# A change to a kernel

A Trainium2 kernel in raw Bass. Each change is traced through the code before it is run; then its result is given, and at the end why.

## The inputs

From the reference program:

~~~python
D_MODEL = 1024
BATCH = 1
SEQ = 256
DEPTH = 1
CHUNK = 64
HEAD_DIM = 64
N_RWKV_HEADS = 8
N_FOX_HEADS = 8
D_RWKV = N_RWKV_HEADS * HEAD_DIM
D_FOX = N_FOX_HEADS * HEAD_DIM
D_MIX = D_RWKV + D_FOX
DECAY_LORA = 64
AAA_LORA = 64
GATE_LORA = 128
R_OFF = 0
K_OFF = D_RWKV
V_OFF = 2 * D_RWKV
WD_OFF = 3 * D_RWKV
AD_OFF = WD_OFF + DECAY_LORA
GD_OFF = AD_OFF + AAA_LORA
RWKV_COLS = GD_OFF + GATE_LORA
FOX_COLS = 4 * D_FOX + N_FOX_HEADS
D_IN = RWKV_COLS + FOX_COLS
Q_BLOCK = 128
N_EXPERTS = 32
TOP_K = 4
D_EXPERT = D_MODEL
SWIGLU_ALPHA = 1.702
SWIGLU_LIMIT = 7.0
EXPERT_BLOCK = 256
NORM_EPS = 1e-6
GN_EPS = 64e-5
N_MOD = 6
kernel_name = 'hybrid_rwkv7_fox_moe_adaln_block'
_drawn_inputs = setup_inputs
def setup_inputs(seed: int = 0):
    key = jax.random.key(seed)
    ks = jax.random.split(key, 32)
    f32 = jnp.float32
    L = DEPTH
    nrm = lambda k, shape, s: jax.random.normal(k, shape, f32) * s
    gain = lambda k, shape: 1.0 + 0.05 * jax.random.normal(k, shape, f32)
    return {
        'x': nrm(ks[0], (BATCH, SEQ, D_MODEL), 1.0),
        'c': nrm(ks[1], (BATCH, D_MODEL), 1.0),
        'w_ada': nrm(ks[2], (L, D_MODEL, N_MOD * D_MODEL), D_MODEL ** -0.5),
        'b_ada': nrm(ks[3], (L, N_MOD * D_MODEL), 0.02),
        'norm1_g': gain(ks[4], (L, D_MODEL)),
        'w_in': nrm(ks[5], (L, D_MODEL, D_IN), D_MODEL ** -0.5),
        'mu_shift': jax.random.uniform(ks[6], (L, RWKV_COLS), f32),
        'w0': jax.random.uniform(ks[7], (L, D_RWKV), f32, -6.0, -1.0),
        'w2': nrm(ks[8], (L, DECAY_LORA, D_RWKV), 0.5 * DECAY_LORA ** -0.5),
        'a0': nrm(ks[9], (L, D_RWKV), 0.5),
        'a2': nrm(ks[10], (L, AAA_LORA, D_RWKV), AAA_LORA ** -0.5),
        'g2': nrm(ks[11], (L, GATE_LORA, D_RWKV), GATE_LORA ** -0.5),
        'k_k': 0.85 + nrm(ks[12], (L, D_RWKV), 0.05),
        'k_a': gain(ks[13], (L, D_RWKV)),
        'r_k': nrm(ks[14], (L, N_RWKV_HEADS, HEAD_DIM), 0.1),
        'gn_w': gain(ks[15], (L, D_RWKV)),
        'gn_b': nrm(ks[16], (L, D_RWKV), 0.02),
        'b_f': jax.random.uniform(ks[17], (L, N_FOX_HEADS), f32, 1.0, 5.0),
        'q_norm_g': gain(ks[18], (L, HEAD_DIM)),
        'k_norm_g': gain(ks[19], (L, HEAD_DIM)),
        'o_norm_g': gain(ks[20], (L, HEAD_DIM)),
        'w_out': nrm(ks[21], (L, D_MIX, D_MODEL), D_MIX ** -0.5),
        'norm2_g': gain(ks[22], (L, D_MODEL)),
        'w_router': nrm(ks[23], (L, D_MODEL, N_EXPERTS), D_MODEL ** -0.5),
        'b_router': nrm(ks[24], (L, N_EXPERTS), 0.01),
        'w_gate_up': nrm(ks[25], (L, N_EXPERTS, D_MODEL, 2 * D_EXPERT), D_MODEL ** -0.5),
        'b_gate_up': nrm(ks[26], (L, N_EXPERTS, 2 * D_EXPERT), 0.02),
        'w_down': nrm(ks[27], (L, N_EXPERTS, D_EXPERT, D_MODEL), D_EXPERT ** -0.5),
        'b_down': nrm(ks[28], (L, N_EXPERTS, D_MODEL), 0.02),
        'final_g': gain(ks[29], (D_MODEL,)),
    }
def setup_inputs(seed=0):
    import zlib
    import numpy as np
    out = dict(_drawn_inputs(seed))
    spreads = {}
    factors = {'gn_w': 2.972,
     'gn_b': 4.077,
     'q_norm_g': 4.365,
     'k_norm_g': 4.3,
     'b_router': 3.106,
     'b_gate_up': 6.822,
     'b_down': 8.0}
    for name, (base, spread) in spreads.items():
        noise = np.random.default_rng([zlib.crc32(name.encode()), seed]).standard_normal(out[name].shape)
        drawn = base * np.exp(spread * noise) if base else spread * noise
        out[name] = jnp.asarray(drawn.astype(out[name].dtype))
    for name, factor in factors.items():
        out[name] = (out[name] * factor).astype(out[name].dtype)
    return out
~~~

## The kernel

This version passes the check below. Parts that the changes do not touch are left out, as marked.

~~~python
import concourse.bass as bass
from concourse import mybir
from contextlib import ExitStack
F32 = mybir.dt.float32
F32R = mybir.dt.float32r
I32 = mybir.dt.int32
I8 = mybir.dt.int8
U32 = mybir.dt.uint32
ALU = mybir.AluOpType
ACT = mybir.ActivationFunctionType
AX = mybir.AxisListType
P = 128
D = 1024
KT = D // P
T = 256
TT = T // P
HD = 64
NH = 8
NF = NH * HD // P
NC = 512
RT = 14
INT = 31
NU = NH * TT
# ... lines 24 to 47 left out
def build(nc, x, c, w_ada, b_ada, norm1_g, w_in, mu_shift, w0, w2, a0, a2, g2, k_k, k_a, r_k, gn_w,
# ... lines 49 to 51 left out
    with ctx:
        sems = {}
        def S(name):
            if name not in sems:
                sems[name] = ctx.enter_context(nc.semaphore(name))
            return sems[name]
# ... lines 58 to 87 left out
        evac = moe("evac", [P, 3, NC])
# ... lines 89 to 97 left out
        def at_slot(n, name, shape, dt=F32, off=0):
            return place(name, shape, dt, base + n * SLOT + off)[0]
# ... lines 100 to 112 left out
        LR = at_slot(4, "LR", [P, NU, 4, P])
# ... lines 114 to 122 left out
        fvt = at_slot(16, "fvt", [P, TT, NH * HD])
# ... lines 124 to 134 left out
        R0 = at_slot(21, "R0", [P, NF, P])
# ... lines 136 to 144 left out
        fsq = at_slot(24, "fsq", [P, NF, T])
# ... lines 146 to 154 left out
        fz = tail("fz", [NH, T])
        ncum = tail("ncum", [NH, T])
# ... lines 157 to 162 left out
        ss = tail("ss", [P, 2])
        rs = tail("rs", [P, 2])
        bfc = tail("bfc", [NH, 1])
        nmid = tail("nmid", [P, NF, TT])
        rmax = tail("rmax", [P, 2, 2])
        rsum = tail("rsum", [P, 2, 2])
        rinv = tail("rinv", [P, 2, 2])
        TMV = at_slot(0, "TMV", [P, TT, NC])
        TA = at_slot(2, "TA", [P, NC], off=2048)
        MV = at_slot(1, "MV", [P, TT, NC])
        QT = at_slot(2, "QT", [P, NF, P])
        Z1 = at_slot(3, "Z1", [P, NF, HD])
        ysq = at_slot(22, "ysq", [P, NF, T])
        yrs = at_slot(23, "yrs", [P, NF, T])
        yT = at_slot(24, "yT", [P, NF, T])
        x1 = at_slot(4, "x1", [P, TT, D])
        gate1 = at_slot(6, "gate1", [P, D])
        shift2 = at_slot(7, "shift2", [P, D])
        scale2 = at_slot(8, "scale2", [P, D])
        n2g = at_slot(9, "n2g", [P, D])
        h2 = at_slot(10, "h2", [P, TT, D])
        h2T = at_slot(12, "h2T", [P, KT, T])
        bgu = at_slot(14, "bgu", [NE, 2 * D])
        wr = at_slot(0, "wr", [P, KT, NE])
        bdn = at_slot(1, "bdn", [NE, D])
        rt = Region(base + 2 * SLOT)
        brt = rt("brt", [P, NE])
        logits = rt("logits", [P, TT, NE])
        top8 = rt("top8", [P, TT, 8])
# ... lines 192 to 218 left out
        bank = [ctx.enter_context(nc.psum_tensor(f"bank{i}", [P, NC], F32)) for i in range(8)]
        def wview(w):
            return w.rearrange("(k p) n -> p k n", p=P)
        stream = [('ada', j) for j in range(4)]
        for j in range(NIN):
            stream += [('in', j), ('ada', 4 + j)]
# ... lines 225 to 231 left out
        def used(n):
            kind, j = stream[n]
            return {'ada': (S("ada_used"), j + 1), 'in': (S("p_mm"), min(4 * j + 4, INT)),
# ... lines 235 to 262 left out
        def tile_of(h):
            return h // 2, slice(HD * (h % 2), HD * (h % 2) + HD)
# ... lines 265 to 268 left out
        def _(sp):
            sp.dma_start(x_sb[:, :, :], x[0].rearrange("(t p) n -> p t n", p=P)).then_inc(S("x_in"), 16)
            for n, (kind, j) in enumerate(stream):
# ... lines 272 to 276 left out
                src = {'ada': w_ada, 'in': w_in, 'out': w_out}[kind][0]
# ... lines 278 to 304 left out
        def _(pool):
            made = [0]
            def step(ins):
                made[0] += 1
                ins.then_inc(S("pool_step"), 1)
                pool.wait_ge(S("pool_step"), made[0])
# ... lines 311 to 320 left out
            keep(blk[:, HD:P], [[0, HD]], -HD, 1)
            keep(blk[:, 0:HD], [[0, HD]], HD - 1, -1)
# ... lines 323 to 325 left out
            step(g.memset(causal[:, :], 0.0))
            keep(causal[:, :], [[-1, P]], 0, 1, ALU.is_ge, -1e30)
            step(g.memset(lev[:, :, :], 0))
            step(g.memset(levT[:, :, :], 0))
            for n, m in enumerate(LEVELS):
                nb = P // (2 * m)
                for t, half, lo_, hi_ in ((lev, 0, m, 2 * m - 1), (levT, 1, 0, m - 1)):
                    v = t[:, n, :].rearrange("p (b w) -> p b w", w=2 * m)[:, :, half * m:half * m + m]
                    step(g.memset(v, 1))
                    keep(v, [[-2 * m, nb], [0, m]], -lo_, 1)
# ... lines 336 to 348 stand in the diff
            for n, t in enumerate((gate1, shift2, scale2)):
                pool.dma_start(t[:, :], mod_d[n * D:(n + 1) * D].partition_broadcast(P))\
                    .then_inc(S("late_in"), 16)
            pool.dma_start(n2g[:, :], norm2_g[0].partition_broadcast(P)).then_inc(S("late_in"), 16)
            pool.dma_start(wr[:, :, :], wview(w_router[0])).then_inc(S("late2_in"), 16)
            pool.dma_start(bdn[:, :], b_down[0]).then_inc(S("late2_in"), 16)
            pool.dma_start(bgu[:, :], b_gate_up[0]).then_inc(S("late2_in"), 16)
            pool.dma_start(brt[:, :], b_router[0].partition_broadcast(P)).then_inc(S("late2_in"), 16)
            step(g.memset(stri[:, :], 1.0))
            keep(stri[:, :], [[1, P]], -1, -1)
            g.iota(iota_e[:, :], pattern=[[1, NE]], base=0, channel_multiplier=0,
# ... lines 360 to 393 left out
        def _(act_e):
# ... lines 395 to 406 left out
            for name, src in (('q_norm_g', q_norm_g), ('k_norm_g', k_norm_g), ('o_norm_g', o_norm_g)):
                for half in range(2):
                    act_e.dma_start(rowv[ROW[name]:ROW[name] + 1, HD * half:HD * half + HD], src)\
# ... lines 410 to 412 left out
            act_e.dma_start(lora_w[0:HD, :], w2[0]).then_inc(S("lora_in"), 16)
            act_e.dma_start(lora_w[HD:P, :], a2[0]).then_inc(S("lora_in"), 16)
# ... lines 415 to 422 left out
            a.activation(rs[:, :], ss[:, :], ACT.Sqrt).then_inc(S("rms_ready"), 1)
# ... lines 424 to 427 left out
                act_e.wait_ge(S("xnT"), k // 2 + 1)
                a.activation(hT[:, k, :], bank[k // 2][:, (k % 2) * T:(k % 2) * T + T], ACT.Identity,
                             bias=modc[:, k:k + 1], scale=modc[:, 8 + k:9 + k]).then_inc(S("hT_ready"), 1)
            def take_tile(m):
                act_e.wait_ge(S("p_mm"), m + 1)
                if m < RT:
                    i = a.activation(pz[:, m, 1:T + 1], bank[m % 4][:, 0:T], ACT.Copy)
                elif m < INT - 1:
                    i = a.activation(pf[:, m - RT, :], bank[m % 4][:, 0:T], ACT.Copy)
                else:
# ... lines 438 to 451 stand in the diff
                    m = 2 * (q % 2) + t
                    src = bank[5 + q % 3][:, t * T:(t + 1) * T]
                    if q < 2:
                        i = a.activation(logd[:, m, :], src, ACT.Sigmoid, bias=colof('w0', m))
                    elif q < 4:
                        i = a.activation(a_f[:, m, :], src, ACT.Sigmoid, bias=colof('a0', m))
# ... lines 458 to 465 stand in the diff
                act_e.wait_ge(S("kksum_mm"), t + 1)
                a.activation(e_b[:, 2 * t:2 * t + 2, :], bank[5 + t][:, :].rearrange("p (m t) -> p m t", m=2),
                             ACT.Sqrt).then_inc(S("kknorm"), 1)
            take_tile(22)
            take_tile(23)
            for m in (24, 25):
                take_tile(m)
            act_e.wait_ge(S("d1_ready"), 1)
            a.activation(e_a[:, :, :], dtmp[:, :, :], ACT.Exp).then_inc(S("exps"), 1)
            a.activation(e_b[:, :, :], dtmp[:, :, :], ACT.Exp, scale=-1.0).then_inc(S("exps"), 1)
            take_tile(26)
            take_tile(27)
            act_e.wait_ge(S("d2_ready"), 1)
            a.activation(e_a[:, :, :], dtmp[:, :, :], ACT.Exp).then_inc(S("exps"), 1)
            take_tile(28)
            take_tile(29)
            take_tile(30)
# ... lines 483 to 496 left out
            for n, (dst, src) in enumerate(((Vt[:, 0, :], bank[5]), (Vt[:, 1, :], bank[6]), (A0t[:, :], bank[7]),
                                            (Kbt[:, :], bank[0]), (nBbt[:, :], bank[1]))):
                act_e.wait_ge(S("tm_T"), n + 1)
# ... lines 500 to 505 left out
            for n in range(2):
                act_e.wait_ge(S("fms"), n + 1)
                a.activation(fsq[:, :, :], fsq[:, :, :], ACT.Sqrt).then_inc(S("frms"), 1)
# ... lines 509 to 515 left out
            for s in range(STEPS):
# ... lines 517 to 521 left out
                if s % 3 == 1:
                    h = s // 3
                    act_e.wait_ge(S("smax"), h + 1)
                    for t in range(TT):
                        cols = slice(0, P) if t == 0 else slice(P, 3 * P)
                        i = a.activation(pr[:, h % 2, cols], pr[:, h % 2, cols], ACT.Exp,
                                         bias=rmax[:, h % 2, t:t + 1], accum_out=rsum[:, h % 2, t:t + 1])
                    i.then_inc(S("sexp"), 1)
                if s and s % 3 == 0:
                    take_prT(s // 3 - 1)
            take_prT(NH - 1)
            act_e.wait_ge(S("o_mm"), NH)
            for t in range(2):
                a.activation(fsq[:, 2 * t:2 * t + 2, :], bank[2 + t][:, :].rearrange("p (m t) -> p m t", m=2),
                             ACT.Square).then_inc(S("osq"), 1)
            for n, (dst, b) in enumerate(((TMV[:, 0, :], 1), (TMV[:, 1, :], 4), (TA[:, :], 6))):
# ... lines 538 to 551 stand in the diff
            act_e.wait_ge(S("yms"), 1)
            a.activation(yrs[:, :, :], yrs[:, :, :], ACT.Sqrt).then_inc(S("yrms"), 1)
            for t in range(TT):
                act_e.wait_ge(S("x1_ready"), 3 + t)
                if t:
                    act_e.wait_ge(S("ss_ready"), TT + t)
                a.activation(x1q[:, :], x1[:, t, :], ACT.Square, accum_out=ss2[:, t:t + 1])\
                 .then_inc(S("ss_ready"), 1)
            act_e.wait_ge(S("ms_ready"), 2)
            a.activation(rs2[:, :], ss2[:, :], ACT.Sqrt).then_inc(S("rms_ready"), 1)
            for t in range(TT):
# ... lines 563 to 580 left out
            def take_acc(i, n):
# ... lines 582 to 589 left out
                a.activation(evac[:, n % 3, :], bank[ACC[n]][:, :], ACT.Copy).then_inc(S("acc_ev"), 1)
# ... lines 591 to 660 left out
            a.activation(rs3[:, :], ss3[:, :], ACT.Sqrt).then_inc(S("rms_ready"), 1)
        @block.vector
        def _(dve):
            v = nc.vector
            made = [0]
            def step(ins):
                made[0] += 1
                ins.then_inc(S("dve_step"), 1)
                dve.wait_ge(S("dve_step"), made[0])
            def ts(out_, in_, s1, s2, op0, op1=None):
                return v.tensor_scalar(out_, in_, s1, s2, op0, op1) if op1 is not None \
                    else v.tensor_scalar(out_, in_, s1, None, op0)
            def stt(out_, in0, s, in1, op0, op1):
                return v.scalar_tensor_tensor(out=out_, in0=in0, scalar=s, in1=in1, op0=op0, op1=op1)
# ... lines 675 to 679 left out
            step(ts(colof('q_norm_g'), colof('q_norm_g'), HD ** -0.5, None, ALU.mult))
            dve.wait_ge(S("ss_ready"), TT)
            ts(ss[:, :], ss[:, :], 1.0 / D, NORM_EPS, ALU.mult, ALU.add).then_inc(S("ms_ready"), 1)
            dve.wait_ge(S("rms_ready"), 1)
            step(v.reciprocal(rs[:, :], rs[:, :]))
            for t in range(TT):
                ts(x_sb[:, t, :], x_sb[:, t, :], rs[:, t:t + 1], None, ALU.mult).then_inc(S("xn_ready"), 1)
            dve.wait_ge(S("csig"), 1)
            step(tt(csil[:, :], csil[:, :], colof('c', 0, 8), ALU.mult))
            def ada(j):
                n = where[('ada', j)]
                dve.wait_ge(*loaded(n))
                if j >= 2:
                    dve.wait_ge(S("acc_used"), j - 1)
                o = acc[:, j % 2, :]
                for k in range(KT):
                    w = raw[:, slot_of(n), k, :]
                    i = stt(o, w, csil[:, k:k + 1], o, ALU.mult, ALU.add) if k \
                        else ts(o, w, csil[:, k:k + 1], None, ALU.mult)
                    if k < KT - 1:
                        step(i)
                    else:
                        i.then_inc(S("ada_used"), 1)
            for j in range(4):
                ada(j)
            dve.wait_ge(S("col_mm"), 1)
            step(tt(modc[:, :], bank[4][:, 0:16], colof('b_ada', 0, 16), ALU.add))
            stt(modc[:, 8:16], modc[:, 8:16], 1.0, colof('norm1_g', 0, 8), ALU.add, ALU.mult)\
                .then_inc(S("modc_ready"), 1)
            def shift(j):
                tiles = range(4 * j, min(4 * j + 4, RT))
                n = len(tiles)
                dve.wait_ge(S("p_ev"), tiles[-1] + 1)
                step(tt(dtmp[:, 0:n, :], pz[:, 4 * j:4 * j + n, 0:T], pz[:, 4 * j:4 * j + n, 1:T + 1],
                        ALU.subtract))
                dst = (r_f, k_f, v_f, lora)[j]
                for t, m in enumerate(tiles):
                    i = stt(dst[:, t, :], dtmp[:, t, :], colof('mu_shift', m), pz[:, m, 1:T + 1],
                            ALU.mult, ALU.add)
# ... lines 719 to 726 stand in the diff
            step(ts(logd[:, :, :], logd[:, :, :], -EXPM05, None, ALU.mult))
            for m in range(NF):
                i = ts(kk_f[:, m, :], k_f[:, m, :], colof('k_k', m), None, ALU.mult)
            step(i)
            tt(dtmp[:, :, :], kk_f[:, :, :], kk_f[:, :, :], ALU.mult).then_inc(S("kksq_ready"), 1)
            ada(9)
            dve.wait_ge(S("kknorm"), 2)
            step(ts(e_b[:, :, :], e_b[:, :, :], 1e-12, None, ALU.max))
            step(v.reciprocal(e_b[:, :, :], e_b[:, :, :]))
            step(tt(kk_f[:, :, :], kk_f[:, :, :], e_b[:, :, :], ALU.mult))
            for m in range(NF):
                i = ts(dtmp[:, m, :], a_f[:, m, :], -1.0, colof('k_a', m), ALU.add, ALU.mult)
            step(i)
            step(stt(k_f[:, :, :], dtmp[:, :, :], 1.0, k_f[:, :, :], ALU.add, ALU.mult))
            tt(b_f_[:, :, :], kk_f[:, :, :], a_f[:, :, :], ALU.mult)
            for m in range(NF):
                i = stt(dtmp[:, m, :], r_f[:, m, :], colof('r_k', m), k_f[:, m, :], ALU.mult, ALU.mult)
            i.then_inc(S("rkk_ready"), 1)
            ada(10)
            for m in range(NF):
                for cc in range(TT):
                    i = v.tensor_tensor_scan(cum[:, m, cc * P:(cc + 1) * P],
                                             ones[:, 0:P], logd[:, m, cc * P:(cc + 1) * P], 0.0,
                                             ALU.mult, ALU.add)
# ... lines 751 to 757 left out
            tt(d1c, cumc, cumc[:, :, HD - 1:HD].to_broadcast([P, NF * TT, P]), ALU.subtract)\
# ... lines 759 to 765 left out
            stt(nBr[:, :, :, :].rearrange("p m c t -> p (m c t)"), b_f_[:, :, :].rearrange("p m t -> p (m t)"), -1.0,
# ... lines 767 to 769 left out
            ada(11)
# ... lines 771 to 779 left out
            tt(R0[:, :, :], r_f[:, :, P:T], e_b[:, :, 0:P], ALU.mult)
# ... lines 781 to 783 left out
            stt(nBb[:, :, :], b_f_[:, :, 0:P], -1.0, e_b[:, :, P:T], ALU.mult, ALU.mult)\
                .then_inc(S("tm_src"), 1)
            dve.wait_ge(S("p_ev"), INT)
            step(ts(ncum[:, :], fz[:, :], -1.0, None, ALU.mult))
# ... lines 788 to 790 left out
            v.memset(rinv[:, :, :], 0.0).then_inc(S("ew_done"), 1)
            dve.wait_ge(S("fln"), 1)
            step(stt(fz[:, :], fz[:, :], 0.0, ncum[:, :], ALU.min, ALU.subtract))
            v.tensor_tensor_scan(ncum[:, :], ones[0:NH, 0:1].to_broadcast([NH, T]), fz[:, :], 0.0,
                                 ALU.mult, ALU.subtract).then_inc(S("ncum_ready"), 1)
            dve.wait_ge(S("tm_T"), 5)
            for n, name in enumerate(('q_norm_g', 'k_norm_g')):
                w = pf[:, 4 * n:4 * n + 4, :]
                tt(fsq[:, :, :], w, w, ALU.mult).then_inc(S("fsq_ready"), 1)
                dve.wait_ge(S("fsum_mm"), 2 * n + 2)
                for t in range(2):
                    i = ts(fsq[:, 2 * t:2 * t + 2, :], bank[2 + t][:, :].rearrange("p (m t) -> p m t", m=2),
                           1.0 / HD, NORM_EPS, ALU.mult, ALU.add)
                i.then_inc(S("fms"), 1)
                dve.wait_ge(S("frms"), n + 1)
                step(v.reciprocal(fsq[:, :, :], fsq[:, :, :]))
                i = stt(w, w, colof(name), fsq[:, :, :], ALU.mult, ALU.mult)
                i.then_inc(S("qk_ready"), 1)
                dve.wait_ge(S("qk_ready"), n + 1)
            dve.wait_ge(S("LR_zero"), 1)
            for u in range(NU):
                dve.wait_ge(S("lr_mm"), u + 1)
                b = bank[4 + u % 4][:, :].rearrange("p (a b t) -> p a (b t)", a=2, b=2)
                v.copy_predicated(LR[:, u, :, :].rearrange("p (a b) t -> p a (b t)", a=2),
# ... lines 815 to 818 left out
            for n, g in enumerate((2, 3, 0, 1)):
# ... lines 820 to 823 left out
                v.copy_predicated(TiT[:, us, :], levT[:, 0:1, :].to_broadcast([P, 4, P]), LR[:, us, 0, :])\
                    .then_inc(S("T_up"), 1)
            def weigh(h):
# ... lines 827 to 830 left out
                tt(p_h[:, 0:P], bank[0][:, 0:P], causal[:, :], ALU.add)
                tt(p_h[:, 2 * P:3 * P], bank[0][:, 2 * P:3 * P], causal[:, :], ALU.add)
# ... lines 833 to 836 left out
                ts(rmax[:, h % 2, :], rmax[:, h % 2, :], -1.0, None, ALU.mult).then_inc(S("smax"), 1)
            def normalize(h):
# ... lines 839 to 841 left out
                ts(p_h[:, 0:P], p_h[:, 0:P], rinv[:, h % 2, 0:1], None, ALU.mult)
                ts(p_h[:, P:3 * P], p_h[:, P:3 * P], rinv[:, h % 2, 1:2], None, ALU.mult)\
# ... lines 844 to 850 left out
                                      bank[6][:, :].rearrange("p (u t) -> p u t", u=4))
                v.copy_predicated(TiT[:, us, :], levT[:, n:n + 1, :].to_broadcast([P, 4, P]),
                                  bank[7][:, :].rearrange("p (u t) -> p u t", u=4))\
                    .then_inc(S("T_up"), 1)
                if s % 3 == 0:
                    weigh(s // 3)
                elif s % 3 == 1:
                    normalize(s // 3)
            dve.wait_ge(S("osum_mm"), 2)
            for t in range(2):
# ... lines 861 to 866 stand in the diff
                i = tt(mix_f[:, 2 * t:2 * t + 2, :], bank[2 + t][:, :].rearrange("p (m t) -> p m t", m=2),
                       fsq[:, 2 * t:2 * t + 2, :], ALU.mult)
            step(i)
# ... lines 870 to 886 stand in the diff
            step(v.reciprocal(yrs[:, :, :], yrs[:, :, :]))
            step(tt(yT[:, :, :], yT[:, :, :], yrs[:, :, :], ALU.mult))
            for m in range(NF):
                i = ts(yT[:, m, :], yT[:, m, :], colof('gn_w', m), colof('gn_b', m), ALU.mult, ALU.add)
            step(i)
            step(tt(yT[:, :, :], yT[:, :, :], bonus[:, :, :], ALU.add))
            tt(mix_r[:, :, :], yT[:, :, :], g_f[:, :, :], ALU.mult).then_inc(S("mixr_ready"), 1)
            dve.wait_ge(S("late_in"), 16 * 5)
            step(stt(scale2[:, :], scale2[:, :], 1.0, n2g[:, :], ALU.add, ALU.mult))
            for j in range(NOUT):
                for t in range(TT):
# ... lines 898 to 904 stand in the diff
            dve.wait_ge(S("rms_ready"), 2)
            step(v.reciprocal(rs2[:, :], rs2[:, :]))
            for t in range(TT):
                step(stt(h2[:, t, :], x1[:, t, :], rs2[:, t:t + 1], scale2[:, :], ALU.mult, ALU.mult))
                tt(h2[:, t, :], h2[:, t, :], shift2[:, :], ALU.add).then_inc(S("h2_ready"), 1)
            for t in range(TT):
                dve.wait_ge(S("h2_ready"), t + 1)
                dve.wait_ge(S("hhi_ready"), t + 1)
                tt(h_lo[:, t, :], h2[:, t, :], h_hi[:, t, :].bitcast(F32), ALU.subtract).then_inc(S("hlo_ready"), 1)
            dve.wait_ge(S("bias_T"), 1)
            bT = bank[7][:, :].rearrange("p (s e) -> p s e", e=NE)
            for cc in range(4):
                tile0 = (0, 8, 4, 12)[cc]
                i = ts(biasT[:, :, cc, :].rearrange("p e s -> p s e"), bT[:, tile0:tile0 + 4, :], float(cc % 2),
                       None, ALU.add)
# ... lines 920 to 923 left out
            step(tt(logits[:, :, :], bank[6][:, 0:TT * NE].rearrange("p (t e) -> p t e", t=TT),
                    brt[:, :].unsqueeze(1).to_broadcast([P, TT, NE]), ALU.add))
# ... lines 926 to 935 left out
            step(v.tensor_reduce(tsum[:, :], texp[:, :, :], AX.X, ALU.add))
            step(v.reciprocal(tsum[:, :], tsum[:, :]))
            step(tt(texp[:, :, :], texp[:, :, :], tsum[:, :].unsqueeze(2).to_broadcast([P, TT, TOPK]), ALU.mult))
            for t in range(TT):
                for k in range(TOPK):
                    i = ts(gk[:, t, k, :], iota_e[:, :], idxf[:, t, k:k + 1], texp[:, t, k:k + 1],
                           ALU.is_equal, ALU.mult)
            step(i)
            step(v.tensor_reduce(gates[:, :, :], gk[:, :, :, :].rearrange("p t k e -> p t e k"), AX.X, ALU.add))
            ts(sel[:, :, :], gates[:, :, :], 0.0, None, ALU.is_gt).then_inc(S("sel_ready"), 1)
            dve.wait_ge(S("rank_mm"), 1)
            step(v.tensor_copy(cnt[:, :], bank[2][:, 2 * NE:3 * NE]))
            for j in range(4):
                i = ts(ge[:, j, :], cnt[:, :], float(CAP * j), None, ALU.is_gt if j else ALU.is_ge)
            step(i)
            step(v.tensor_reduce(nblk[:, :], ge[:, :, :].rearrange("p j e -> p e j"), AX.X, ALU.add))
            step(v.tensor_tensor_scan(binc[:, :], ones[:, 0:NE], nblk[:, :], 0.0, ALU.mult, ALU.add))
            step(tt(bexc[:, :], binc[:, :], nblk[:, :], ALU.subtract))
            step(ts(bexc[:, :], bexc[:, :], float(CAP), None, ALU.mult))
            step(tt(pos[:, :, :], bank[2][:, 0:TT * NE].rearrange("p (t e) -> p t e", t=TT),
                    bexc[:, :].unsqueeze(1).to_broadcast([P, TT, NE]), ALU.add))
            step(stt(pos[:, :, :], pos[:, :, :], 1.0, sel[:, :, :], ALU.add, ALU.mult))
            step(ts(pos[:, :, :], pos[:, :, :], -1.0, None, ALU.add))
            step(tt(icmp[:, :, :], binc[0:1, :].unsqueeze(1).to_broadcast([1, NI + 2, NE]),
                    iota_i[:, :].unsqueeze(2).to_broadcast([1, NI + 2, NE]), ALU.is_le))
            step(v.tensor_reduce(isum[:, :], icmp[:, :, :], AX.X, ALU.add))
            ts(items[:, :], isum[:, :], float(NE - 1), None, ALU.min).then_inc(S("items_ready"), 1)
            ts(last_item[:, :], binc[0:1, :], -1.0, None, ALU.add).then_inc(S("items_ready"), 1)
            ts(n_items[:, :], binc[0:1, NE - 1:NE].to_broadcast([1, 2]), float(-NE), None, ALU.add).then_inc(S("items_ready"), 1)
# ... lines 965 to 971 left out
                def step(self, name, ins):
                    self.at[name] = len(self.at) + 1
                    ins.then_inc(S("item_step"), 1)
# ... lines 975 to 981 left out
            def select(i):
                e_i = dve.value_load(items[0:1, bass.ds(i, 1)], min_val=0, max_val=NE - 1)
                for t in range(TT):
                    ins = ts(onehot[:, t, :, :], slots[:, :, :], pos[:, t, bass.ds(e_i, 1)], None, ALU.is_equal)
# ... lines 986 to 990 left out
            def pick_tokens(i, body):
                dve.wait_ge(S("gatehot_ready"), i + 1)
                body.step("slots", ts(slots[:, :, :], slots[:, :, :], float(CAP), None, ALU.add))
# ... lines 994 to 998 left out
            def join_a(i, cc, body):
# ... lines 1000 to 1005 left out
                body.step(f"a{cc}", tt(dst, b[:, :, 0, :], bias_i[:, cc, :].unsqueeze(2).to_broadcast([P, 4, CAP]),
                                       ALU.add))
            def join_b(i, cc, body):
                dst, b = joined(cc)
                body.wait(f"a{cc}")
                tt(dst, b[:, :, 1, :], dst, ALU.add).then_inc(S("tr_ev"), 1)
            def gate_min(i, pair):
                dve.wait_ge(S("tr_ev"), 4 * i + 2 * pair + 1)
                ts(gated[:, pair, :, :], gated[:, pair, :, :], LIMIT, None, ALU.min).then_inc(S("gate_ready"), 1)
            def up_clip(i, pair, body):
                dve.wait_ge(S("tr_ev"), 4 * i + 2 * pair + 2)
                body.step(f"clip{pair}", ts(ups[:, pair, :, :], ups[:, pair, :, :], 1.0 - LIMIT, 1.0 + LIMIT,
# ... lines 1018 to 1076 left out
            for t in range(TT):
                for half in range(NOUT):
                    cols = slice(half * NC, (half + 1) * NC)
                    i = tt(yo[:, t, cols], bank[4 + 2 * t + half][:, :], gate2[:, cols], ALU.mult)
                step(i)
                tt(yo[:, t, :], yo[:, t, :], x1e[:, t * D:(t + 1) * D], ALU.add).then_inc(S("xo_ready"), 1)
            dve.wait_ge(S("ss_ready"), 3 * TT)
            ts(ss3[:, :], ss3[:, :], 1.0 / D, NORM_EPS, ALU.mult, ALU.add).then_inc(S("ms_ready"), 1)
            dve.wait_ge(S("rms_ready"), 3)
            step(v.reciprocal(rs3[:, :], rs3[:, :]))
            for t in range(TT):
                stt(yo[:, t, :], yo[:, t, :], rs3[:, t:t + 1], fg, ALU.mult, ALU.mult).then_inc(S("out_ready"), 1)
        @block.tensor
        def _(pe):
            mm, tr = nc.tensor.matmul, nc.tensor.transpose
# ... lines 1092 to 1101 left out
            for j in range(4):
                pe.wait_ge(S("ada_used"), j + 1)
                for s in range(4):
                    i = mm(bank[4][:, 4 * j + s:4 * j + s + 1], acc[:, j % 2, s * P:(s + 1) * P], ones[:, 0:1],
                           start=True, stop=True)
                i.then_inc(S("acc_used"), 1)
            mm(bank[4][:, 16:17], ident[:, :], ones[:, 0:1], start=True, stop=True).then_inc(S("col_mm"), 1)
            def project(m):
                n = where[('in', m // 4)]
                pe.wait_ge(*loaded(n))
                if m >= 4:
                    pe.wait_ge(S("p_ev"), m - 3)
                else:
                    pe.wait_ge(S("hT_ready"), KT)
                w = P if m < INT - 1 else NH
                for k in range(KT):
                    i = mm(bank[m % 4][0:w, 0:T], raw[:, slot_of(n), k, (m % 4) * P:(m % 4) * P + w], hT[:, k, :],
                           start=(k == 0), stop=(k == KT - 1))
                i.then_inc(S("p_mm"), 1)
            def mod_row(j):
                pe.wait_ge(S("ada_used"), 5 + j)
                o = bank[4][0:NROWS, :]
                if j == 0:
                    pe.wait_ge(S("modc_ready"), 1)
                    pe.wait_ge(S("brows_in"), 16)
                    mm(o, ident[0:NROWS, 0:NROWS], brows[:, :], start=True, stop=False)
                i = mm(o, pick[:, NROWS - j:2 * NROWS - j], acc[:, j % 2, :], start=False, stop=j == NROWS - 1)
                i.then_inc(S("acc_used"), 1)
            def head_sums(src, banks, done, acc_=None):
# ... lines 1131 to 1142 stand in the diff
                if q >= 3:
                    pe.wait_ge(S("lora_ev"), q - 2)
                for t in range(2):
                    m = 2 * (q % 2) + t
                    o = bank[5 + q % 3][:, t * T:(t + 1) * T]
                    cols = slice(m * P, (m + 1) * P)
                    if q < 2:
                        i = mm(o, lora_w[0:HD, cols], loraa[0:HD, 0, :], start=True, stop=True)
                    elif q < 4:
                        i = mm(o, lora_w[HD:P, cols], loraa[HD:P, 0, :], start=True, stop=True)
# ... lines 1153 to 1177 stand in the diff
            for t in range(TT):
                for m in range(NF):
                    i = tr(bank[5 + t][:, m * P:(m + 1) * P], v_f[:, m, t * P:(t + 1) * P], ident[:, :])
                i.then_inc(S("tm_T"), 1)
            pe.wait_ge(S("p_ev"), INT)
            for n, (src, b) in enumerate(((A0, 7), (Kb, 0), (nBb, 1))):
                pe.wait_ge(S("tm_src"), n + 1)
                for m in range(NF):
                    i = tr(bank[b][:, m * P:(m + 1) * P], src[:, m, :], ident[:, :])
                i.then_inc(S("tm_T"), 1)
            pe.wait_ge(S("fsq_ready"), 1)
            head_sums(fsq, (2, 3), "fsum_mm")
            pe.wait_ge(S("fsq_ready"), 2)
            head_sums(fsq, (2, 3), "fsum_mm")
# ... lines 1192 to 1196 left out
            for u in range(NU):
                cc, (m, rows) = u // NH, tile_of(u % NH)
# ... lines 1199 to 1205 left out
                ar = AR[rows, m, cc, :, :].rearrange("p b t -> p (b t)")
                mm(b[:, 0:2 * P], nBr[rows, m, cc, :], ar, start=True, stop=True)
                mm(b[:, 2 * P:4 * P], Kr[rows, m, cc, :], ar, start=True, stop=True).then_inc(S("lr_mm"), 1)
            pe.wait_ge(S("lr_ev"), NU)
            for u in range(NU):
                cc, h = u // NH, u % NH
                i = mm(bank[cc][:, h * HD:(h + 1) * HD], LR[:, u, 2, :], Vt[:, cc, h * HD:(h + 1) * HD],
                       start=True, stop=True)
                if h == NH - 1:
                    i.then_inc(S("mv_mm"), 1)
            pe.wait_ge(S("qk_ready"), 2)
            for g in (2, 3, 0, 1):
                if g == 0:
                    pe.wait_ge(S("mv_ev"), TT)
                for n in range(4):
                    i = tr(bank[g][:, n * P:(n + 1) * P], LR[:, 4 * g + n, 0, :], ident[:, :])
                i.then_inc(S("nL_T"), 1)
            pe.wait_ge(S("ncum_ready"), 1)
            def scores(h):
                m, rows = tile_of(h)
                if h:
                    pe.wait_ge(S("s_ev"), h)
                for t in range(TT):
                    n = (t + 1) * P
                    o = bank[0][:, t * P:t * P + n]
                    mm(o, pf[rows, m, t * P:(t + 1) * P], pf[rows, 4 + m, 0:n], start=True, stop=False)
                    i = mm(o, ident[0:NH, h:h + 1].to_broadcast([NH, P]), ncum[:, 0:n], start=False, stop=True)
# ... lines 1233 to 1240 left out
            def attend(h):
                m, rows = tile_of(h)
                pe.wait_ge(S("prT_ready"), h + 1)
                vcols = slice(h * HD, (h + 1) * HD)
                o = bank[2 + m // 2][rows, (m % 2) * T:(m % 2) * T + T]
                mm(o[:, 0:P], fvt[:, 0, vcols], prT[:, h % 2, 0:P], start=True, stop=True)
                mm(o[:, P:T], fvt[:, 0, vcols], prT[:, h % 2, P:2 * P], start=True, stop=False)
                mm(o[:, P:T], fvt[:, 1, vcols], prT[:, h % 2, 2 * P:3 * P], start=False, stop=True)\
                    .then_inc(S("o_mm"), 1)
            def level_x(s):
# ... lines 1251 to 1254 left out
                for n in range(4):
                    u = 4 * g + n
                    i = mm(bank[(1, 4)[s % 2]][:, n * P:(n + 1) * P], LR[:, u, 0, :], Ti[:, u, :],
                           start=True, stop=True)
                i.then_inc(S("x_mm"), 1)
            def level_t(s):
# ... lines 1261 to 1264 left out
                for n in range(4):
                    u = 4 * g + n
                    if two:
                        mm(bank[6][:, n * P:(n + 1) * P], TiT[:, u, :], XT_[:, s % 2, n, :], start=True, stop=True)
                    i = mm(bank[7][:, n * P:(n + 1) * P], XT_[:, s % 2, n, :], TiT[:, u, :], start=True, stop=True)
# ... lines 1270 to 1280 left out
                    turn_probs(s // 3)
            attend(NH - 1)
            pe.wait_ge(S("T_up"), 4 + STEPS)
            for n, (cc, rhs, b) in enumerate(((0, MV[:, 0, :], 1), (1, MV[:, 1, :], 4), (1, A0t[:, :], 6))):
                for h in range(NH):
                    i = mm(bank[b][:, h * HD:(h + 1) * HD], TiT[:, cc * NH + h, :], rhs[:, h * HD:(h + 1) * HD],
                           start=True, stop=True)
                i.then_inc(S("tx_mm"), 1)
            pe.wait_ge(S("osq"), 2)
            head_sums(fsq, (0, 5), "osum_mm")
            def outputs(u, last_):
# ... lines 1292 to 1298 stand in the diff
            for h in range(NH):
                m, rows = tile_of(h)
                vcols = slice(h * HD, (h + 1) * HD)
                o = bank[7][rows, m * HD:(m + 1) * HD]
                mm(o, Kbt[:, vcols], Vt[:, 0, vcols], start=True, stop=False)
# ... lines 1304 to 1313 stand in the diff
                i, _ = outputs(u, True)
            i.then_inc(S("y_mm"), 1)
            pe.wait_ge(S("QT_ready"), 1)
            pe.wait_ge(S("z_ev"), 1)
            for u in range(NH, NU):
                m, rows = tile_of(u % NH)
                _, o = outputs(u, False)
                i = mm(o, Z1[rows, m, :], QT[rows, m, :], start=False, stop=True)
# ... lines 1322 to 1336 stand in the diff
                        src = mix_f[:, k - 4, t * P:(t + 1) * P] if k >= 4 else mix_r[:, k, t * P:(t + 1) * P]
                        i = mm(o[:, :], src, raw[:, slot_of(n), k, :], start=(n_k == 0), stop=(n_k == 7))
                    i.then_inc(S("wo_mm"), 1)
            pe.wait_ge(S("late2_in"), 16 * 4)
            pe.wait_ge(S("x1_ready"), 2)
            for s in range(16):
                i = tr(bank[7][:, s * NE:(s + 1) * NE], bgu[:, s * P:(s + 1) * P], ident[0:NE, 0:NE])
            i.then_inc(S("bias_T"), 1)
            pe.wait_ge(S("h2_ready"), TT)
            for n in range(4):
                for k in (2 * n, 2 * n + 1):
# ... lines 1348 to 1352 left out
            for t in range(TT):
                for k in range(KT):
                    i = mm(bank[6][:, t * NE:(t + 1) * NE], h2T[:, k, t * P:(t + 1) * P], wr[:, k, :],
# ... lines 1356 to 1359 left out
            mm(bank[2][:, 0:NE], stri[:, :], sel[:, 0, :], start=True, stop=True)
            mm(bank[2][:, NE:2 * NE], ones[:, :], sel[:, 0, :], start=True, stop=False)
            mm(bank[2][:, NE:2 * NE], stri[:, :], sel[:, 1, :], start=False, stop=True)
            mm(bank[2][:, 2 * NE:3 * NE], ones[:, :], sel[:, 0, :], start=True, stop=False)
            mm(bank[2][:, 2 * NE:3 * NE], ones[:, :], sel[:, 1, :], start=False, stop=True)\
# ... lines 1365 to 1370 left out
            for t in range(TT):
                for half in range(NOUT):
                    i = mm(bank[4 + 2 * t + half][:, :], gT[:, t * P:(t + 1) * P], bdn[:, half * NC:(half + 1) * NC],
                           start=True, stop=False)
            i.then_inc(S("init_mm"), 1)
            def gather(i, half):
# ... lines 1377 to 1383 left out
                for n in range(2 * TT):
                    t, part = n // 2, (h_hi, h_lo)[n % 2]
                    g = mm(bank[3][:, :], onehot[:, t, :, :].rearrange("p a c -> p (a c)"),
                           part[:, t, half * NC:(half + 1) * NC], start=(n == 0), stop=(n == 2 * TT - 1))
                g.then_inc(S("xg_mm"), 1)
            def turn_tokens(i):
                pe.wait_ge(S("xg_ready"), 2 * i + 2)
                for k in range(KT):
                    g = mm(bank[3][:, k * CAP:(k + 1) * CAP], xg[0:CAP, k * P:(k + 1) * P],
# ... lines 1393 to 1401 left out
            def multiply(i, cc, h, quarters=(0, 1)):
# ... lines 1403 to 1421 left out
                for j in range(4 * h + 2 * quarters[0], 4 * h + 2 * quarters[-1] + 2):
                    for w in (w_hi, w_lo):
# ... lines 1424 to 1429 left out
                        g = mm(o[:, :], src[:, k, :, :].rearrange("p a c -> p (a c)"), w[:, cc % 2, j, :],
# ... lines 1431 to 1433 left out
            def turn(i, cc):
                pe.wait_ge(S("acc_ev"), EC * i + cc + 1)
                for s in range(4):
                    g = tr(bank[ACC[cc]][:, s * P:(s + 1) * P], evac[:, cc % 3, s * P:(s + 1) * P], ident[:, :])
                g.then_inc(S("turned"), 1)
            def scatter(i, half, last_=False):
                pe.wait_ge(S("acc_ev"), EC * i + half + 5)
                pe.wait_ge(S("scat_ready"), i + 1)
                for t in range(TT):
                    g = mm(bank[4 + 2 * t + half][:, :], scat[:, t * P:(t + 1) * P], evac[:, (4 + half) % 3, :],
# ... lines 1444 to 1502 left out
~~~

## The check

Each version is built for the chip and then run in the instruction-level simulator with its race detector on. The run must end, and the outputs must be finite and agree with the reference within bounds. A version can fail by a data race, a semaphore race, a deadlock, NaN or inf, wrong values, a read of memory that it has not written, or a refusal by the build. The simulator fills memory that was never written with NaN and refuses most reads of bytes that still belong to an earlier tile.

## Change 1, to the kernel above

~~~diff
--- before.py
+++ after.py
@@ -336,13 +336,13 @@
                     keep(v, [[2 * m, nb], [0, m]], hi_, -1)
             g.iota(slots[:, :, :], pattern=[[0, 2], [1, CAP]], base=0, channel_multiplier=0,
                    allow_small_or_imprecise_dtypes=True).then_inc(S("consts"), 1)
+            pool.wait_ge(S("ew_done"), 1)
+            pool.wait_ge(S("tm_T"), 2)
+            g.memset(LR[:, :, :, :], 0.0).then_inc(S("LR_zero"), 1)
             pool.wait_ge(*used(NS + T_CHUNK - RING))
             for t in (Ti, TiT):
                 g.tensor_copy(t[:, :, :], ident[:, :].unsqueeze(1).to_broadcast([P, NU, P]))\
                  .then_inc(S("T_ident"), 1)
-            pool.wait_ge(S("ew_done"), 1)
-            pool.wait_ge(S("tm_T"), 2)
-            g.memset(LR[:, :, :, :], 0.0).then_inc(S("LR_zero"), 1)
             pool.wait_ge(S("y_mm"), 3)
             pool.wait_ge(S("mod_out"), 16)
             pool.dma_start(x1[:, :, :], x[0].rearrange("(t p) n -> p t n", p=P)).then_inc(S("late_in"), 16)
@@ -438,14 +438,12 @@
                     act_e.wait_ge(S("bf_in"), 16)
                     i = a.activation(fz[:, :], bank[m % 4][0:NH, 0:T], ACT.Identity, bias=bfc[:, 0:1])
                 i.then_inc(S("p_ev"), 1)
-            for m in range(16):
+            for m in range(15):
                 take_tile(m)
             act_e.wait_ge(S("shifted"), 4)
             a.activation(loraa[0:HD, 0, :], lora[0:HD, 0, :], ACT.Tanh)
             a.activation(loraa[HD:P, 0, :], lora[HD:P, 0, :], ACT.Copy)
             a.activation(loraa[:, 1, :], lora[:, 1, :], ACT.Sigmoid).then_inc(S("lora_act"), 1)
-            take_tile(16)
-            take_tile(17)
             for q in range(6):
                 act_e.wait_ge(S("lora_mm"), q + 1)
                 for t in range(2):
@@ -458,8 +456,8 @@
                     else:
                         i = a.activation(g_f[:, m, :], src, ACT.Copy)
                 i.then_inc(S("lora_ev"), 1)
-            take_tile(18)
-            take_tile(19)
+            for m in range(15, 20):
+                take_tile(m)
             for m in (20, 21):
                 take_tile(m)
             for t in range(2):
@@ -538,14 +536,14 @@
                 act_e.wait_ge(S("tx_mm"), n + 1)
                 a.activation(dst, bank[b][:, :], ACT.Copy).then_inc(S("tx_ev"), 1)
             a.activation(pf[:, 12:16, :], pf[:, 12:16, :], ACT.Sigmoid).then_inc(S("ogate"), 1)
-            act_e.wait_ge(S("oms"), 1)
-            a.activation(fsq[:, :, :], fsq[:, :, :], ACT.Sqrt).then_inc(S("orms"), 1)
             act_e.wait_ge(S("z_mm"), 1)
             a.activation(Z1[:, :, :], bank[7][:, 0:T].rearrange("p (m v) -> p m v", m=NF), ACT.Copy)\
              .then_inc(S("z_ev"), 1)
+            act_e.wait_ge(S("oms"), 1)
+            a.activation(fsq[:, :, :], fsq[:, :, :], ACT.Sqrt).then_inc(S("orms"), 1)
             for t in range(2):
                 act_e.wait_ge(S("y_mm"), 2 + t)
-                a.activation(yT[:, 2 * t:2 * t + 2, :], bank[t][:, :].rearrange("p (m t) -> p m t", m=2),
+                a.activation(yT[:, 2 * t:2 * t + 2, :], bank[(1, 6)[t]][:, :].rearrange("p (m t) -> p m t", m=2),
                              ACT.Copy).then_inc(S("yT_ready"), 1)
             act_e.wait_ge(S("yc_ready"), 1)
             a.activation(ysq[:, :, :], yT[:, :, :], ACT.Square).then_inc(S("ysq_ready"), 1)
@@ -719,8 +717,8 @@
                 i.then_inc(S("shifted"), 1)
             dve.wait_ge(S("consts"), 2)
             for j in range(4):
+                ada(4 + j)
                 shift(j)
-                ada(4 + j)
             ada(8)
             dve.wait_ge(S("shifted"), 4)
             dve.wait_ge(S("lora_ev"), 6)
@@ -861,6 +859,9 @@
                 i = ts(fsq[:, 2 * t:2 * t + 2, :], bank[(0, 5)[t]][:, :].rearrange("p (m t) -> p m t", m=2),
                        1.0 / HD, NORM_EPS, ALU.mult, ALU.add)
             i.then_inc(S("oms"), 1)
+            dve.wait_ge(S("q_mm"), 1)
+            tt(QT[:, :, :], bank[4][:, :].rearrange("p (m t) -> p m t", m=NF), R0[:, :, :], ALU.add)\
+                .then_inc(S("QT_ready"), 1)
             dve.wait_ge(S("orms"), 1)
             step(v.reciprocal(fsq[:, :, :], fsq[:, :, :]))
             for t in range(2):
@@ -870,17 +871,14 @@
             dve.wait_ge(S("ogate"), 1)
             stt(mix_f[:, :, :], mix_f[:, :, :], colof('o_norm_g'), pf[:, 12:16, :], ALU.mult, ALU.mult)\
                 .then_inc(S("mixf_ready"), 1)
-            dve.wait_ge(S("q_mm"), 1)
-            tt(QT[:, :, :], bank[5][:, :].rearrange("p (m t) -> p m t", m=NF), R0[:, :, :], ALU.add)\
-                .then_inc(S("QT_ready"), 1)
             dve.wait_ge(S("ymean_mm"), 2)
             for t in range(2):
-                i = stt(yT[:, 2 * t:2 * t + 2, :], bank[2 + t][:, :].rearrange("p (m t) -> p m t", m=2), -1.0 / HD,
+                i = stt(yT[:, 2 * t:2 * t + 2, :], bank[(4, 7)[t]][:, :].rearrange("p (m t) -> p m t", m=2), -1.0 / HD,
                         yT[:, 2 * t:2 * t + 2, :], ALU.mult, ALU.add)
             i.then_inc(S("yc_ready"), 1)
             dve.wait_ge(S("yvar_mm"), 2)
             for t in range(2):
-                i = ts(yrs[:, 2 * t:2 * t + 2, :], bank[4 + t][:, :].rearrange("p (m t) -> p m t", m=2),
+                i = ts(yrs[:, 2 * t:2 * t + 2, :], bank[(0, 5)[t]][:, :].rearrange("p (m t) -> p m t", m=2),
                        1.0 / HD, GN_EPS, ALU.mult, ALU.add)
             i.then_inc(S("yms"), 1)
             dve.wait_ge(S("yrms"), 1)
@@ -898,7 +896,7 @@
                     n = 2 * j + t
                     cols = slice(j * NC, (j + 1) * NC)
                     dve.wait_ge(S("wo_mm"), n + 1)
-                    step(tt(evac[:, t, :], bank[(6, 7, 0, 1)[n]][:, :], gate1[:, cols], ALU.mult))
+                    step(tt(evac[:, t, :], bank[(2, 3, 1, 6)[n]][:, :], gate1[:, cols], ALU.mult))
                     tt(x1[:, t, cols], x1[:, t, cols], evac[:, t, :], ALU.add).then_inc(S("x1_ready"), 1)
             dve.wait_ge(S("ss_ready"), 2 * TT)
             ts(ss2[:, :], ss2[:, :], 1.0 / D, NORM_EPS, ALU.mult, ALU.add).then_inc(S("ms_ready"), 1)
@@ -1131,12 +1129,10 @@
                 for t in range(2):
                     mm(bank[banks[t]][:, :], blk[:, :], src[:, 2 * t:2 * t + 2, :].rearrange("p m t -> p (m t)"),
                        start=True, stop=True).then_inc(S(done), 1)
-            for m in range(16):
+            for m in range(15):
                 project(m)
-                if m in (7, 11, 15):
-                    mod_row((m - 7) // 4)
-            project(16)
-            project(17)
+                if m in (3, 7, 11, 14):
+                    mod_row(m // 4)
             pe.wait_ge(S("lora_act"), 1)
             pe.wait_ge(S("lora_in"), 16 * 3)
             for q in range(6):
@@ -1153,25 +1149,24 @@
                     else:
                         i = mm(o, g2_sb[:, cols], loraa[:, 1, :], start=True, stop=True)
                 i.then_inc(S("lora_mm"), 1)
-            for m in range(18, 20):
+            for m in range(15, 20):
                 project(m)
-            mod_row(3)
+            mod_row(4)
             pe.wait_ge(S("kksq_ready"), 1)
             pe.wait_ge(S("consts"), 2)
             pe.wait_ge(S("lora_ev"), 6)
             head_sums(dtmp, (5, 6), "kksum_mm")
             for m in range(20, 24):
                 project(m)
-            mod_row(4)
+            mod_row(5)
             pe.wait_ge(S("rkk_ready"), 1)
             pe.wait_ge(S("kknorm"), 2)
             head_sums(dtmp, (5, 6), "bon_mm")
             for m in range(24, 28):
                 project(m)
-            mod_row(5)
+            mod_row(6)
             for m in range(28, INT):
                 project(m)
-            mod_row(6)
             mod_row(7)
             pe.wait_ge(S("shifted"), 3)
             pe.wait_ge(S("bon_ev"), 2)
@@ -1292,7 +1287,7 @@
                 cc, h = u // NH, u % NH
                 m, rows = tile_of(h)
                 vcols = slice(h * HD, (h + 1) * HD)
-                o = bank[m // 2][rows, (m % 2) * T + cc * P:(m % 2) * T + (cc + 1) * P]
+                o = bank[(1, 6)[m // 2]][rows, (m % 2) * T + cc * P:(m % 2) * T + (cc + 1) * P]
                 mm(o, Vt[:, cc, vcols], LR[:, u, 3, :], start=True, stop=False)
                 return mm(o, TMV[:, cc, vcols], LR[:, u, 1, :], start=False, stop=last_), o
             pe.wait_ge(S("tx_ev"), 1)
@@ -1304,10 +1299,9 @@
                 i = mm(o, nBbt[:, vcols], TMV[:, 0, vcols], start=False, stop=True)
             i.then_inc(S("z_mm"), 1)
             pe.wait_ge(S("tx_ev"), 3)
-            pe.wait_ge(S("oms"), 1)
             for h in range(NH):
                 m, rows = tile_of(h)
-                i = mm(bank[5][rows, m * P:(m + 1) * P], TA[:, h * HD:(h + 1) * HD], LR[:, NH + h, 1, :],
+                i = mm(bank[4][rows, m * P:(m + 1) * P], TA[:, h * HD:(h + 1) * HD], LR[:, NH + h, 1, :],
                        start=True, stop=True)
             i.then_inc(S("q_mm"), 1)
             for u in range(NH):
@@ -1322,15 +1316,16 @@
                 if u % 4 == 3:
                     i.then_inc(S("y_mm"), 1)
             pe.wait_ge(S("yT_ready"), 2)
+            head_sums(yT, (4, 7), "ymean_mm")
+            pe.wait_ge(S("ysq_ready"), 1)
+            pe.wait_ge(S("oms"), 1)
+            head_sums(ysq, (0, 5), "yvar_mm")
             pe.wait_ge(S("mixf_ready"), 1)
-            head_sums(yT, (2, 3), "ymean_mm")
-            pe.wait_ge(S("ysq_ready"), 1)
-            head_sums(ysq, (4, 5), "yvar_mm")
             for j in range(NOUT):
                 n = where[('out', j)]
                 pe.wait_ge(*loaded(n))
                 for t in range(TT):
-                    o = bank[(6, 7, 0, 1)[2 * j + t]]
+                    o = bank[(2, 3, 1, 6)[2 * j + t]]
                     for n_k, k in enumerate((4, 5, 6, 7, 0, 1, 2, 3)):
                         if k == 0:
                             pe.wait_ge(S("mixr_ready"), 1)
~~~

### Trace

1. Hunks in order.
 - Pool: the `LR` memset (`LR_zero`) moves ahead of the `Ti`/`TiT` copies (`T_ident`).
 - ACT: 15 tiles instead of 16 before the lora activations; tiles 15 to 19 come after the lora loop.
 - ACT tail: the `z_ev` copy goes ahead of the `orms` Sqrt; y is read from banks 1, 6.
 - DVE: `ada(4 + j)` goes before `shift(j)`.
 - DVE tail: the `QT` add moves ahead of the `orms` wait and reads bank 4; ymean is read from banks 4, 7, yvar from 0, 5, out from 2, 3, 1, 6.
 - PE: `mod_row` 0..3 after m = 3, 7, 11, 14; `mod_row` 4..7 later; projections 15..19 after lora.
 - PE tail: outputs in banks 1, 6, q in bank 4, the `oms` wait and the `mixf_ready` wait moved, head sums and out banks renumbered.

2. Pool. Can `ew_done` depend on the `Ti` copies now behind it? `ew_done` comes from `v.memset(rinv...)`, after `p_ev` INT. The printed DVE lines before it wait only on projections, exps and ada work, none of them on `T_ident`. `tm_T` 2 comes from PE transposes of `v_f`. The memset keeps its own two waits. The waits for `T_ident` are in left-out lines, so whether some reader leaned on `LR_zero` for `Ti` is not shown. No failure is visible here.

3. ada and mod_row counts. `ada(j)` waits `acc_used >= j-1`; `mod_row(j)` waits `ada_used >= 5+j`.
 - First trip: PE projects 0..3, then `mod_row(0)` wants `ada_used` 5. DVE runs `ada(4)` first, needing `acc_used` 3, and the j < 4 loop gives 4. That closes.
 - Middle: `ada(6)` wants 5, given by `mod_row(0)`; `ada(7)` wants 6, from `mod_row(1)` after project(7), which wants `ada_used` 6, reached before `shift(1)`.
 - `mod_row(3)` after project(14) wants `ada_used` 8. `ada(7)` follows `shift(2)`, which wants `p_ev` 12, and ACT takes tiles 0..14 freely.
 - Last: `ada(11)` wants 10, from `mod_row(5)` after project(23). `mod_row(7)` wants 12 after project(30).
 - project(30) wants `p_ev` 27, so tile 26 must be taken. ACT takes it after the first exps, whose `d1_ready` precedes `ada(11)`. No cycle.

4. Ring of weights. The stream alternates `in j`, `ada 4+j`, and its size RING is left out. With 4 slots, the load of `ada 8` (n = 13) waits for `ada 6`, and `in 5` (n = 14) waits for `p_mm` 16. With 3 slots, `ada 8` itself waits for `p_mm` 16. project(15) needs only the lora phase, whose start needs `shifted` 4. That needs tile 13 and `ada(7)`, not `ada(8)`. Neither size gives a cycle.

5. Does lora start before its inputs? `shift(3)` covers tiles 12 and 13, so `p_ev` 14 suffices; ACT has taken tiles 0..14 and then waits `shifted` 4. project(19) wants `p_ev` 16, which ACT gives after the six lora evictions. PE has issued those six groups before. `head_sums(dtmp, (5, 6))` still waits `lora_ev` 6.

6. PSUM bank 4 while mod rows accumulate. Between `mod_row(0)` and `mod_row(7)` the projections use banks 0..3, and lora and head sums use 5..7. No start touches bank 4. `mod_row(0)` waits `modc_ready`, after DVE's read of bank 4.

7. Tail banks.
 - Bank 4 for q: old content was the second tx result; PE waits `tx_ev` 3. Closed.
 - Banks 1 and 6 for outputs: also emptied by `tx_ev` 3. `y_mm` 2 fires at u = 11 (h = 0..3, m = 0, 1, bank 1), `y_mm` 3 at u = 15 (bank 6). ACT's `(1, 6)[t]` matches.
 - ymean in 4, 7: bank 4's reader gives `QT_ready`, bank 7's gives `z_ev`, and PE waited for both. yvar in 0, 5: PE waits `oms`.
 - out in 2, 3: DVE's mix read of those banks precedes `mixf_ready`, still waited for first. Banks 1, 6: `yT_ready` 2.

8. Wait order in the tail. DVE: `oms`, `q_mm`, QT, `orms`. ACT: `z_mm`, `z_ev`, `oms`, `orms`, `y_mm` 2. PE: `z_mm`, `q_mm`, `QT_ready`, `z_ev`, `y_mm`. PE no longer needs `oms` before q. There is no circular wait.

9. SBUF behind the tail. `fsq = at_slot(24, "fsq", [P, NF, T])` and `yT = at_slot(24, "yT", [P, NF, T])`: both are 4 * 256 * 4 = 4096 bytes per partition at `base + 24 * SLOT`, the same bytes. What keeps ACT's write of `yT` behind DVE's last use of `fsq`?
 - DVE's uses: after `dve.wait_ge(S("orms"), 1)`, `step(v.reciprocal(fsq...))` reads and writes it, then `tt(mix_f..., bank[2 + t]..., fsq[:, 2 * t:2 * t + 2, :], ALU.mult)` reads it.
 - ACT's write: after `act_e.wait_ge(S("y_mm"), 2 + t)`, an `ACT.Copy` into `yT[:, 2 * t:2 * t + 2, :]`.

10. Before the change. DVE did reciprocal, `mix_f`, `mixf_ready`, and only then the QT add with `QT_ready`. PE waits `QT_ready` before u = 8..15, so `y_mm` 2 implied that `mix_f` had read `fsq`. The order hung on QT's place in the DVE stream.

11. After the change. `QT_ready` comes from an add issued before the `orms` wait. `y_mm` 2 therefore implies `oms`, `q_mm`, `QT_ready` and `z_ev`, nothing later on DVE. ACT's own order puts its Sqrt (`orms`) before the copy, but `orms` releases DVE rather than reporting that it is done. The ACT lines from `orms` to the copy stand whole in the diff and hold only the `y_mm` wait. PE's `mixf_ready` wait also comes after `yT_ready` 2, too late to help.

12. Is the overlap real? After Sqrt, DVE has a reciprocal over 1024 elements and two multiplies reading PSUM, while PE may already have finished the y groups. ACT can then write `yT[:, 0:2, :]` while DVE uses `fsq[:, 0:2, :]`. Engines have separate instruction streams ordered only by semaphores, as the Trainium skill's architecture page ("The Big Picture") states. The pair is unordered on every schedule, even where timing separates it.

13. Remaining moves. `QT` at slot 2 is 2048 bytes, below `TA` at offset 2048; its write now follows `q_mm`, hence `tx_ev` 3 and the Z matmuls. `ysq` and `yrs` are written after `yc_ready` and `yvar_mm`, both behind `mix_f` on DVE. These close as far as printed.

14. Weighing. The counts, ring and banks close. The one fault is the `fsq`/`yT` alias in slot 24, whose ordering edge went away with the earlier `QT_ready`. It may also give wrong values, but the race detector should meet the unordered write first. The forecast is a data race between ACT's copy into `yT` and DVE's use of `fsq`.

Verdict before the run: it fails with a data race (chance of passing: 4 in 100).

### Result

The version failed with a data race.

~~~text
RaceCondition: Single-core race (core 0)
WRITE(yT_146) without proper synchronization with prior op WRITE(fsq_115) which is DVE instruction #324, but this WRITE is only synchronized with DVE instructions through #323.
Prior Instruction I-1804 : DVE Reciprocal wait:S[orms]>=1 out=[dt.float32@fsq_115_set:[[1024, 128], [1, 1024]]] in=[dt.float32@fsq_115_set:[[1024, 128], [1, 1024]]]  update:S[dve_step]++1
Current Instruction I-920 : ACT Activation wait:S[y_mm]>=2 out=[dt.float32@yT_146_set:[[1024, 128], [1, 512]]] in=[dt.float32@bank1_set:[[512, 128], [1, 512]], 0, 1, 0] func=ActivationFunctionType.Copy  update:S[yT_ready]++1
~~~

## Trying a fix

Steps 9 to 11 found this: ACT I-920 writes `yT_146` after `y_mm` 2, synchronized through DVE #323, one short of reciprocal #324 on `fsq_115`. ACT must wait for `mixf_ready`. Pool's DMAs behind `y_mm` 3 lost the same edge, likely needed for left-out placements.

~~~diff
--- before.py
+++ after.py
@@ -345,4 +345,5 @@
                  .then_inc(S("T_ident"), 1)
             pool.wait_ge(S("y_mm"), 3)
+            pool.wait_ge(S("mixf_ready"), 1)
             pool.wait_ge(S("mod_out"), 16)
             pool.dma_start(x1[:, :, :], x[0].rearrange("(t p) n -> p t n", p=P)).then_inc(S("late_in"), 16)
@@ -542,4 +543,5 @@
             act_e.wait_ge(S("oms"), 1)
             a.activation(fsq[:, :, :], fsq[:, :, :], ACT.Sqrt).then_inc(S("orms"), 1)
+            act_e.wait_ge(S("mixf_ready"), 1)
             for t in range(2):
                 act_e.wait_ge(S("y_mm"), 2 + t)
~~~

`mixf_ready` follows the reciprocal and both reads of `fsq`, so ACT's copies are ordered behind them. DVE reaches it through `orms` and `ogate`, both issued earlier on ACT, so no cycle arises. The Pool wait keeps the input DMAs behind `mix_f`. PE's early q and y work stays. The remaining risk is a left-out reader that leaned on the old order, or a fault later in the tail; both look small. Chance of passing: 88 in 100.

The patched version passed the check.

The pass bears out ACT's wait: it cures the race that the trace found. No run tested the Pool wait alone; that it is needed was a guess at left-out placements, and the patched version was not run on a chip. ACT's `yT` copies no longer overlap the `mix_f` work, so PE's `mixf_ready` wait after `yT_ready` 2 adds no ordering. One such wait on PE before the increment that makes `y_mm` 2 would cover both waiters, ACT and Pool, but it would hold PE's y groups behind `mix_f`.

## Why change 1 failed

A wait proves of another engine only the work that the increments it counted were ordered behind. Tiles that share bytes need an edge from the last use of the old tile to the first write of the new one. The printed placements put `fsq` and `yT` both in slot 24. Before the change the edge ran through `QT_ready`, issued after the `mix_f` reads. The Trainium skill's architecture page says that engines run in parallel and are ordered only by semaphores, so a chip could corrupt `mix_f` or `yT`.

The trace in hindsight. The forecast was right. Steps 9 to 11 decided it.

Recounted: `acc_used` and `ada_used` values, stream indices 13 and 14, the `y_mm` values, and 4096 and 2048 bytes all hold.

Step 14's "The one fault" is not established: as far as printed, the same early `QT_ready` also leaves Pool's DMAs after `y_mm` 3 unordered with the `mix_f` work. The steps never tested this, and the patched version adds a `mixf_ready` wait there. Whether bytes collide rests on placements left out.

Step 2 on `T_ident` and step 4 on RING rested on left-out lines. The patched version keeps those moves and passed. Step 2's list of DVE waits is too short: the printed lines before `ew_done` also wait on `consts`, `lora_ev` and `kknorm`, among others. None of them names `T_ident`, so its conclusion stands as far as printed.

To carry over. When a signalling instruction moves earlier on its engine, list what its increment used to imply, and check every consumer downstream, including other engines and DMAs, that reads or overwrites what the work now left behind it writes, or that overwrites what this work reads, under whatever tile name.
